# A change to a kernel

A Trainium2 kernel in raw Bass. Each change is traced through the code before it is run; then its result is given, and at the end why.

## The inputs

From the reference program:

~~~python
D_MODEL = 2048
BATCH = 1
SEQ = 256
DEPTH = 1
CHUNK = 64
MIX_WIDTH = D_MODEL
GLA_HEADS = 4
GLA_DV = MIX_WIDTH // 2 // GLA_HEADS
GLA_DK = GLA_DV // 2
GLA_GATE_RANK = 16
GLA_TAU = 16.0
RET_HEADS = 4
RET_DV = MIX_WIDTH // 2 // RET_HEADS
RET_DK = RET_DV
ROPE_BASE = 10000.0
PEER_HEADS = 8
PEER_NKEYS = 128
PEER_N = PEER_NKEYS * PEER_NKEYS
PEER_QDIM = 256
PEER_TOPK = 16
PEER_TOKEN_BLOCK = 128
LN_EPS = 1e-5
DEEPNORM_ALPHA = (2 * DEPTH) ** 0.25
DEEPNORM_BETA = (8 * DEPTH) ** -0.25
PROJ_SIZES = (GLA_HEADS * GLA_DK, GLA_HEADS * GLA_DK, GLA_HEADS * GLA_DV, GLA_HEADS * GLA_DV, GLA_GATE_RANK,
              RET_HEADS * RET_DK, RET_HEADS * RET_DK, RET_HEADS * RET_DV, RET_HEADS * RET_DV)
PROJ_COLS = sum(PROJ_SIZES)
VALUE_SLOTS = (2, 7)
kernel_name = "hybrid_gla_retention_peer_block"
_drawn_inputs = setup_inputs
def setup_inputs(seed: int = 0) -> dict:
    key = jax.random.key(seed)
    ks = jax.random.split(key, 16)
    f32 = jnp.float32
    def nrm(k, shape, scale):
        return jax.random.normal(k, shape, f32) * scale
    col_scale = jnp.concatenate([jnp.full((n,), DEEPNORM_BETA if i in VALUE_SLOTS else 1.0, f32)
                                 for i, n in enumerate(PROJ_SIZES)])
    return {
        "x": nrm(ks[0], (BATCH, SEQ, D_MODEL), 1.0),
        "w_in": nrm(ks[1], (DEPTH, D_MODEL, PROJ_COLS), D_MODEL ** -0.5) * col_scale,
        "w_gla_gate_up": nrm(ks[2], (DEPTH, GLA_GATE_RANK, GLA_HEADS * GLA_DK), GLA_GATE_RANK ** -0.5),
        "b_gla_gate": nrm(ks[3], (DEPTH, GLA_HEADS * GLA_DK), 0.1),
        "gla_norm_g": 1.0 + nrm(ks[4], (DEPTH, GLA_HEADS * GLA_DV), 0.02),
        "ret_norm_g": 1.0 + nrm(ks[5], (DEPTH, RET_HEADS * RET_DV), 0.02),
        "w_out": nrm(ks[6], (DEPTH, MIX_WIDTH, D_MODEL), MIX_WIDTH ** -0.5 * DEEPNORM_BETA),
        "ln1_g": 1.0 + nrm(ks[7], (DEPTH, D_MODEL), 0.02),
        "ln1_b": nrm(ks[8], (DEPTH, D_MODEL), 0.02),
        "w_peer_q": nrm(ks[9], (DEPTH, D_MODEL, PEER_HEADS * PEER_QDIM), D_MODEL ** -0.5),
        "peer_subkeys": nrm(ks[10], (DEPTH, PEER_HEADS, 2, PEER_NKEYS, PEER_QDIM // 2), (PEER_QDIM // 2) ** -0.5),
        "peer_u": nrm(ks[11], (DEPTH, PEER_N, D_MODEL), D_MODEL ** -0.5),
        "peer_v": nrm(ks[12], (DEPTH, PEER_N, D_MODEL), DEEPNORM_BETA),
        "ln2_g": 1.0 + nrm(ks[13], (DEPTH, D_MODEL), 0.02),
        "ln2_b": nrm(ks[14], (DEPTH, D_MODEL), 0.02),
    }
def setup_inputs(seed=0):
    import zlib
    import numpy as np
    out = dict(_drawn_inputs(seed))
    spreads = {}
    factors = {'gla_norm_g': 3.24, 'ret_norm_g': 3.302, 'ln2_g': 2.781, 'ln2_b': 2.788}
    for name, (base, spread) in spreads.items():
        noise = np.random.default_rng([zlib.crc32(name.encode()), seed]).standard_normal(out[name].shape)
        drawn = base * np.exp(spread * noise) if base else spread * noise
        out[name] = jnp.asarray(drawn.astype(out[name].dtype))
    for name, factor in factors.items():
        out[name] = (out[name] * factor).astype(out[name].dtype)
    return out
~~~

## The kernel

This version passes the check below. Parts that the changes do not touch are left out, as marked.

~~~python
import numpy as np
from contextlib import ExitStack
import concourse.bass as bass
from concourse import mybir
F32 = mybir.dt.float32
F32R = mybir.dt.float32r
U32 = mybir.dt.uint32
ALU = mybir.AluOpType
ACT = mybir.ActivationFunctionType
AX = mybir.AxisListType
P = 128
T, D = 256, 2048
TT, KT = T // P, D // P
CH = 64
NCH = T // CH
GH, GDK, GDV = 4, 128, 256
RH, RDK, RDV = 4, 256, 256
RANK = 16
PH, NK, TOPK = 8, 128, 16
COL = 512
EPS = 1e-5
ALPHA = 2 ** 0.25
LOW = -3.0e38
# ... lines 24 to 30 stand in the diff
S_PAIRS = P // S_PAIR
LN2_TURN = P // 4 - 1
UR = 6
U_UNROLL = 72
U_TWO = 48
A_END, V_END, B_END, O_END, Q_END = 6, 10, 14, 18, 22
STEPS = 8
VRING = 8
LEAD = 3
RING, HI_RING = 8, 4
LEVELS = 6
LOG_GAMMA = np.log(1.0 - 2.0 ** (-5.0 - np.arange(RH, dtype=np.float32))).astype(np.float32)
KEEP = {"ident": P, "iota": P}
MIX = {"cos": T, "sin": T, "scan": T, "masks": (LEVELS + 1) * P, "decay": 3 * RH * P}
def constants():
    c = {}
    c["ident"] = np.eye(P, dtype=np.float32)
    c["iota"] = np.broadcast_to(np.arange(P, dtype=np.float32), (P, P))
    half = RDK // 2
# ... lines 50 to 56 left out
    c["masks"] = np.concatenate([*masks, m == n], axis=1)
# ... lines 58 to 60 left out
    c["decay"] = np.concatenate([b for g in LOG_GAMMA for b in tiles(g)], axis=1)
    p = np.arange(P)
    c["tok"] = np.stack([p, p // 4 * (2 * P) + p % 4], axis=1)
    pack = lambda names: np.ascontiguousarray(np.concatenate([c[k].astype(np.float32) for k in names], axis=1))
    return pack([*KEEP, "tok"]), pack(MIX)
def build(nc, x, w_in, w_up, b_gate, gla_g, ret_g, w_out, ln1_g, ln1_b, w_q, subkeys, peer_u, peer_v,
          ln2_g, ln2_b, keep_c, mix_c, out):
    ctx = ExitStack()
    with ctx:
        sem = lambda name: ctx.enter_context(nc.semaphore(name))
        base = -(-nc.sbuf_base // 64) * 64
        K = 1024
        def at(name, off, shape, dt=F32):
            return nc.alloc_sbuf_tensor_at(name, shape, dt, offset=base + off)
        BIG, HT, WRK, CST = 0, 128 * K, 160 * K, 200 * K
        act_w = at("act_w", BIG, [P, 2, T // 4, P // 2, 4])
        xT = at("xT", HT, [P, 2, KT, T], F32R)
# ... lines 78 to 83 left out
        mixc = at("mixc", WRK, [P, sum(MIX.values())])
        x_sb = at("x_sb", WRK + 13 * K, [P, TT, D])
        o_sb = at("o_sb", WRK + 13 * K, [P, TT, D])
        gains = at("gains", BIG + 96 * K, [P, D])
# ... lines 88 to 90 left out
        wup = at("wup", WRK + 37 * K, [P, GH * GDK])
# ... lines 92 to 95 left out
        q_in = at("q_in", WRK + 29 * K, [P, 4, T])
        a_far = at("a_far", WRK + 33 * K, [P, GH, P])
        q_far = at("q_far", WRK + 35 * K, [P, GH, 4, CH])
# ... lines 99 to 103 left out
        ln1g_sb, ln1b_sb = at("ln1g_sb", BIG + 48 * K, [P, D]), at("ln1b_sb", BIG + 56 * K, [P, D])
        x_again = at("x_again", BIG + 112 * K, [P, TT, D])
        h1_rows = at("h1_rows", BIG + 112 * K, [P, TT, D])
        n_perm = at("n_perm", BIG + 80 * K, [P, TT, D])
# ... lines 108 to 120 left out
        u_raw = [at(f"u_raw{s}", off, [P, 4 * COL]) for s, off in enumerate((WRK, WRK + 8 * K, BIG + 64 * K))]
        u_t = at("u_t", WRK + 16 * K, [P, UR, 4 * P])
        u_lo = at("u_lo", WRK + 16 * K, [P, UR, 4 * P], F32R)
        u_hi = at("u_hi", WRK + 28 * K, [P, UR, 4 * P], F32R)
        hot_j = at("hot_j", CST, [P, 4, P])
        hot_i = at("hot_i", CST + 2560, [P, 4, P])
        pick_i = at("pick_i", CST + 4608, [P, T])
        far_act = at("far_act", CST + 5632, [P, 2, P])
        tok = at("tok", CST + 7680, [P, 2])
        pick_tmp = at("pick_tmp", BIG + 112 * K, [P, 4, P])
        pick_at = at("pick_at", BIG + 114 * K, [P, 2, P], U32)
        cross_sb = [at("cross_early", CST + 2560, [P, T]), at("cross_late", CST + 6656, [P, T])]
        HALF = D // 2
        v_raw = at("v_raw", WRK, [P, VRING, HALF])
        v_lo = at("v_lo", WRK, [P, VRING, HALF], F32R)
        v_hi = at("v_hi", HT, [P, 4, HALF], F32R)
        m_hi = at("m_hi", CST + 2560, [P, 2, T], F32R)
        m_lo = at("m_lo", CST, [P, 2, T], F32R)
        v_hi_end, v_hi_late = at("v_hi_end", HT + 16 * K, [P, 4, HALF], F32R), at("v_hi_late", BIG + 48 * K, [P, 4, HALF], F32R)
        m_hi4, m_lo4 = at("m_hi4", BIG + 8 * K, [P, 4, T], F32R), at("m_lo4", BIG + 12 * K, [P, 4, T], F32R)
        v_late_raw = at("v_late_raw", BIG + 32 * K, [P, 4, HALF])
        v_late_lo = at("v_late_lo", BIG + 32 * K, [P, 4, HALF], F32R)
        h1_again = at("h1_again", BIG + 16 * K, [P, TT, D])
# ... lines 144 to 151 stand in the diff
        NEAR = P * (P // 2) * P
        act_dram = nc.dram_tensor("act_dram", [2 * NEAR, 1], F32, kind="Internal").ap()
        act_near = act_dram[0:NEAR].rearrange("(j n) o -> j (n o)", j=P)
        act_far = act_dram[NEAR:2 * NEAR].rearrange("(i j t) o -> i j (t o)", j=P, t=P)
        at_dram = nc.dram_tensor("at_dram", [P, 2 * P], U32, kind="Internal").ap()
        gate_dram = nc.dram_tensor("gate_dram", [P, P], F32, kind="Internal").ap()
        def cols(tensor, table, name):
            off = 0
            for k, n in table.items():
                if k == name:
                    return tensor[:, off:off + n]
                off += n
        ident = cols(keepc, KEEP, "ident")
        iota = cols(keepc, KEEP, "iota")
        mc = lambda name: cols(mixc, MIX, name)
        bias4 = small[:, 0:4]
        stat6 = small[:, 8:8 + 96].rearrange("p (n s) -> p n s", s=6)
        mv = small[:, 104:136].rearrange("p (n s) -> p n s", s=2)
        rstd = small[:, 136:152]
        power = small[:, 152:168]
        var16 = small[:, 168:184]
        last_e = small[:, 184:200]
        shift = small[:, 184:186]
        gmax = small[:, 184:200]
        LOW_ROW = 32
        STACK = LOW_ROW + RANK
        wup_sb = wup[0:STACK, :]
        glrT = at("glrT", CST + 4608, [P, T])
        ps = ctx.enter_context(nc.psum_tensor("ps", [P, 8, 512], F32))
        def bank(i, n=1):
            return ps[:, i:i + n, :].rearrange("p a b -> p (a b)")
        lvl_x = bank(6, 2)
        iota_ps = bank(6)[:, 0:P]
        pick = bank(2, 2).rearrange("p (n a) -> p n a", a=TOPK)
        def tile_w(half, il):
# ... lines 187 to 192 stand in the diff
            return (4 * j + f) % UR
        keep_in, mix_in, glrw_in, wup_in = sem("keep_in"), sem("mix_in"), sem("glrw_in"), sem("wup_in")
        wup_zero, glr_half = sem("wup_zero"), sem("glr_half")
        x_in = [sem(f"x_in{i}") for i in range(4)]
        x_half, raw_half, hi_half, lo_half = sem("x_half"), sem("raw_half"), sem("hi_half"), sem("lo_half")
        raw_in = [sem(f"raw_in{i}") for i in range(RING)]
        step_free, hi_done, lo_done, acc_free = sem("step_free"), sem("hi_done"), sem("lo_done"), sem("acc_free")
        tr_done, tr_hi, tr_lo = sem("tr_done"), sem("tr_hi"), sem("tr_lo")
        glrw_hi, glrw_lo, glr_done, glrT_done, logit_done = (sem(n) for n in ("glrw_hi", "glrw_lo", "glr_done", "glrT_done", "logit_done"))
        logsig_act, b_done, decay_act, decay_d, decay_done = (sem(n) for n in ("logsig_act", "b_done", "decay_act", "decay_d", "decay_done"))
        lvl_diff, lvl_exp, lvl_ready, lvl_mm, lvl_acc = (sem(n) for n in ("lvl_diff", "lvl_exp", "lvl_ready", "lvl_mm", "lvl_acc"))
        far_sb, lvl_free, o_mm, o_norm = sem("far_sb"), sem("lvl_free"), sem("o_mm"), sem("o_norm")
        rot_done, rs_mm, ra_done, ro_mm, ro_norm = (sem(n) for n in ("rot_done", "rs_mm", "ra_done", "ro_mm", "ro_norm"))
        sig_done, stat_done, rstd_done, gains_in = (sem(n) for n in ("sig_done", "stat_done", "rstd_done", "gains_in"))
        x2_in, ln1_in, y_half, h1_out, h1_in, h1_made = (sem(n) for n in ("x2_in", "ln1_in", "y_half", "h1_out", "h1_in", "h1_made"))
        ln1_rows_in = sem("ln1_rows_in")
        n_block = sem("n_block")
        busy_rows = sem("busy_rows")
        sk_in, sk_mm, sk_sb, score_mm, score_sb = (sem(n) for n in ("sk_in", "sk_mm", "sk_sb", "score_mm", "score_sb"))
        soft_d, soft_e, ijg_done, ijg_mm, ijg_sb = (sem(n) for n in ("soft_d", "soft_e", "ijg_done", "ijg_mm", "ijg_sb"))
        u_in = [sem(f"u_in{s}") for s in range(3)]
        ut_done, uhi_done, ulo_done, uparts_free, gelu_done, gelu_free = (
            sem(n) for n in ("ut_done", "uhi_done", "ulo_done", "uparts_free", "gelu_done", "gelu_free"))
# ... lines 216 to 218 left out
        v_hi_done, m_hi_done, v_lo_done, v_free, sum_done = sem("v_hi_done"), sem("m_hi_done"), sem("v_lo_done"), sem("v_free"), sem("sum_done")
# ... lines 220 to 223 left out
        row_in = [sem(f"row_in{s}") for s in range(S_SLOTS)]
        row_added, far_added = sem("row_added"), sem("far_added")
        last_in, y_done, y_pool, out_done = sem("last_in"), sem("y_done"), sem("y_pool"), sem("out_done")
        v_late, late_hi, late_lo, mlo_done, bank_read, gain_ps, shift_ps, shift_done, n_done = (sem(n) for n in ("v_late", "late_hi", "late_lo", "mlo_done", "bank_read", "gain_ps", "shift_ps", "shift_done", "n_done"))
# ... lines 228 to 232 left out
        v_rows = peer_v[0].rearrange("(i j) d -> i j d", j=P)
        def raw_count(g):
            return 16 * (g + 1) if not isinstance(g, int) or g < O_END else 16 * O_END + 64 * (g + 1 - O_END)
# ... lines 236 to 241 left out
        def _(sp):
            def load_step(g, k, w, col):
                sp.wait_ge(step_free, STEPS * g + k + 1)
                sp.dma_start(raw[:, k, :].rearrange("p (k n) -> p k n", k=2), w_rows(w, k)[:, :, bass.ds(col, COL)]).then_inc(raw_in[k], 16)
# ... lines 246 to 271 left out
            for g in range(A_END, B_END):
# ... lines 273 to 281 left out
                if g == A_END + 2:
                    sp.wait_ge(lvl_acc, LEVELS)
                    sp.dma_start(gains[:, 0:D // 2], gla_g[0:1, :].to_broadcast([P, D // 2])).then_inc(gains_in, 16)
                    sp.dma_start(gains[:, D // 2:], ret_g[0:1, :].to_broadcast([P, D // 2])).then_inc(gains_in, 16)
            with sp.Fori(B_END, O_END - 1) as g:
                load(g, w_out[0], (g - B_END) * COL)
            half_row = lambda h: slice(h * HALF, (h + 1) * HALF)
            for k in range(STEPS):
                load_step(O_END - 1, k, w_out[0], (O_END - 1 - B_END) * COL)
                if k % 2:
                    dst, row, c = (ln1g_sb, ln1_g, half_row(k // 2)) if k < 4 else (ln1b_sb, ln1_b, half_row(k // 2 - 2))
                    sp.dma_start(dst[:, c], row[0:1, c].to_broadcast([P, HALF])).then_inc(ln1_rows_in, 16)
# ... lines 294 to 307 left out
            def load_u(i, s):
                for q in range(4):
                    sp.dma_start(u_raw[s][32 * q:32 * q + 32, :].rearrange("p (b d) -> p b d", b=4),
                                 u_rows[bass.ds(i, 1), q].rearrange("i l b d -> l (i b) d")).then_inc(u_in[s], 16)
# ... lines 312 to 323 left out
            def far_store(n, s):
                sp.wait_ge(far_done, n + 1)
                sp.dma_start(act_far[bass.ds(n, 1)].rearrange("i j t -> (i j) t"), far_act[:, s, :]).then_inc(far_out[s], 16)
# ... lines 327 to 335 left out
            sp.sem_inc(v_free, VRING)
            def load_v(i, s, freed=None):
                for h in range(2):
                    if freed is not None:
                        sp.wait_ge(v_free, freed + 2 * s + h + 1)
                    sp.dma_start(v_raw[:, 2 * s + h, :], v_rows[bass.ds(i, 1), :, half_row(h)].rearrange("i j d -> j (i d)")).then_inc(v_in[s], 16)
# ... lines 342 to 353 left out
            def beside(n):
                if n < 4:
                    sp.dma_start(v_late_raw[:, n, :], v_rows[P - 2 + n // 2][:, half_row(n % 2)]).then_inc(v_late, 16)
                elif n < 8:
                    a, c = n // 2 - 2, half_row(n % 2)
                    sp.dma_start(h1_again[:, a, c], h1_dram[a * P:(a + 1) * P, c]).then_inc(h1_in, 16)
                else:
                    sp.dma_start(ln2b_sb[:, half_row(n - 8)], ln2_b[0:1, half_row(n - 8)].to_broadcast([P, HALF])).then_inc(last_in, 16)
# ... lines 362 to 368 left out
            for ii in range(P // 4 - 3, P // 4):
                for s in range(4 if ii < P // 4 - 1 else 2):
                    load_v(ii * 4 + s, s, ii * 8)
                if ii == LN2_TURN:
                    sp.wait_ge(far_added, 1)
                    for h in range(2):
                        sp.dma_start(ln2g_sb[:, half_row(h)], ln2_g[0:1, half_row(h)].to_broadcast([P, HALF])).then_inc(last_in, 16)
            def store(a, b, done, n):
                c = slice(b * COL, (b + 1) * COL)
                sp.wait_ge(done, n)
                sp.dma_start(out[0, a * P:(a + 1) * P, c], h1_again[:, a, c]).then_inc(out_done, 16)
# ... lines 380 to 398 left out
        def _(act):
# ... lines 400 to 517 left out
            def gelu(ii, j, far):
                act.wait_ge(u_sum, ii * 6 + j + 1)
                z = u_bank(j)[:, 0:T]
                if far:
                    if not isinstance(ii, int) or ii * 6 + j >= P // 2 + 2:
                        act.wait_ge(far_out[j % 2], 16 * (ii * 3 + j // 2 - P // 4))
                    act.activation(far_act[:, j % 2, :], z[:, P:T], ACT.Gelu).then_inc(far_done, 1)
                act.activation(u_bank(j)[:, T:2 * T] if far else tile_w(0, ii * 6 + j), z if far else by_four(z), ACT.Gelu).then_inc(gelu_done, 1)
            def u_tile(ii, j, late=0, far=False):
# ... lines 527 to 529 left out
                gelu(ii, j - 2, far)
# ... lines 531 to 550 left out
            for i in range(U_TURN // 6 * 6, U_SPREAD + 2):
# ... lines 552 to 563 left out
            for j in range(6):
                u_tile(U_SPREAD // 6 + 1, j, 1, far=True)
# ... lines 566 to 570 left out
            with act.Fori(U_SPREAD // 6 + 2, P // 6) as ii:
                for j in range(6):
                    u_tile(ii, j, 1, far=True)
            u_tile(P // 6, 0, 1, far=True)
            u_tile(P // 6, 1, 1, far=True)
            cross(P // 6, 0, 1)
            gelu(P // 6, 0, True)
            def v_first(s):
# ... lines 579 to 581 left out
                act.wait_ge(spread_free, P - U_SPREAD)
# ... lines 583 to 590 left out
            def v_high(ii, s, half):
                act.wait_ge(v_in[s], ii * 32 + 32)
                act.wait_ge(v_free, ii * 8 + 2 * s + 5)
                act.activation(v_hi[:, 2 * (s % 2), :], v_raw[:, 2 * s, :], ACT.Copy).then_inc(v_hi_done, 1)
                act.wait_ge(v_free, ii * 8 + 2 * s + 6)
# ... lines 596 to 609 left out
            act.wait_ge(gelu_free, P - U_SPREAD)
            with act.Fori(P // 8, P // 4 - 2) as ii:
                for s in range(4):
                    v_high(ii, s, 1)
            for s in range(4):
                v_high(P // 4 - 2, s, 1)
                if s % 2 == 0:
                    v_high_late(s // 2)
            act.wait_ge(far_added, 1)
            for s in range(2):
                act.wait_ge(v_in[s], P // 4 * 32)
                act.activation(v_hi_end[:, 2 * s, :], v_raw[:, 2 * s, :], ACT.Copy).then_inc(v_hi_done, 1)
                m_high(m_hi4[:, s, :], P - 4 + s, 1, m_hi_done)
            for s in range(2):
                act.activation(v_hi_end[:, 2 * s + 1, :], v_raw[:, 2 * s + 1, :], ACT.Copy).then_inc(v_hi_done, 1)
            def last_scaled(a, b, n):
                act.wait_ge(shift_done, n)
                act.activation(h1_again[:, a, b * COL:(b + 1) * COL], h1_again[:, a, b * COL:(b + 1) * COL], ACT.Identity,
                               bias=shift[:, a:a + 1], scale=rstd[:, a:a + 1]).then_inc(n_done, 1)
            act.wait_ge(last_in, 64)
            for b in range(4):
                act.wait_ge(bank_read, b + 1)
# ... lines 632 to 639 stand in the diff
            for a in range(TT):
                dve.bn_stats(stat6[:, 4 * a + c, :], y[:, a, c * COL:(c + 1) * COL])
        def norm_apply(dve, o, gain, shift, a, done):
            dve.scalar_tensor_tensor(o, o, mv[:, a, 0:1], gain, ALU.subtract, ALU.mult)
            dve.drain()
            dve.scalar_tensor_tensor(o, o, rstd[:, a:a + 1], shift, ALU.mult, ALU.add).then_inc(done, 1)
        def part(row, f0, n):
            return row.rearrange("p (q f l) -> p q f l", q=4, f=KT)[:, :, f0:f0 + n, :]
        def turn_lo(dve, use, c):
            dve.wait_ge(tr_hi, use * 8 + c + 1)
            sl = slice(2 * c, 2 * c + 2)
            dve.tensor_tensor(xT_lo[:, sl, :].rearrange("p a b -> p (a b)"), bank(4 + c % 4),
                              xT_hi[:, sl, :].rearrange("p a b -> p (a b)").bitcast(F32), ALU.subtract).then_inc(tr_lo, 1)
        @block.vector
        def _(dve):
            def w_low(k, done):
                dve.tensor_tensor(w_lo[:, k, 0:COL], raw[:, k, 0:COL], w_hi[:, k, 0:COL].bitcast(F32), ALU.subtract).then_inc(done, 1)
            dve.memset(hot_j[:, 0:2, :], 1.0).then_inc(busy_rows, 1)
            dve.memset(power[:], -0.5)
# ... lines 659 to 669 left out
            dve.tensor_tensor(glrT[0:STACK, :], bank(4)[0:STACK, 0:T], glr_x[0:STACK, :], ALU.add).then_inc(glrT_done, 1)
# ... lines 671 to 673 left out
            for h in range(GH):
                dve.tensor_scalar(k_out[:, h, :], bank(5, 2)[:, h * T:(h + 1) * T], bias4[:, h:h + 1], 0.0, ALU.add, ALU.min)
# ... lines 676 to 679 left out
            for h in range(GH):
                dve.tensor_tensor_scan(b_cum[:, h, :], mc("scan"), k_out[:, h, :], 0.0, ALU.mult, ALU.add)
# ... lines 682 to 688 left out
            dve.tensor_scalar(gq, gq, float(np.float32(GDK ** -0.5)), None, ALU.mult)
# ... lines 690 to 716 left out
            def rotate(g):
# ... lines 718 to 728 left out
                dve.tensor_tensor(dst[:, :, 1, :], t2, rot_tmp[:, :, 1, :], ALU.add).then_inc(rot_done, 1)
# ... lines 730 to 759 left out
            for h in range(GH):
                dve.wait_ge(o_mm, h + 1)
                head_stats(h)
                c = slice(h * GDV, (h + 1) * GDV)
# ... lines 764 to 768 left out
            dve.scalar_tensor_tensor(v4, v4, EPS, mva[:, :, 0:4, 1], ALU.add, ALU.add).then_inc(stat_done, 1)
# ... lines 770 to 774 left out
            def ret_norm():
# ... lines 776 to 779 left out
                dve.tensor_scalar(pairs(var16)[:, :, 4:8], mva[:, :, 4:8, 1], EPS, None, ALU.add).then_inc(stat_done, 1)
                for h in range(RH):
                    c = slice(K + h * RDV, K + (h + 1) * RDV)
# ... lines 783 to 786 left out
            def mix_block(n):
# ... lines 788 to 793 left out
                for h in (2 * n, 2 * n + 1):
                    c = slice(h * GDV, (h + 1) * GDV)
# ... lines 796 to 808 left out
            for g in range(B_END, O_END - 1):
                c = slice((g - B_END) * COL, (g - B_END + 1) * COL)
                dve.wait_ge(step_free, used(g))
                dve.scalar_tensor_tensor(y_sb[:, :, c], x_again[:, :, c], float(ALPHA),
                                         ps[:, 2 * (g % 2):2 * (g % 2) + 2, :], ALU.mult, ALU.add).then_inc(acc_free, 1)
                dve.drain()
                stat_block(dve, y_sb, g - B_END)
            def y_last(a):
                g, c = O_END - 1, slice(3 * COL, 4 * COL)
                ins = dve.scalar_tensor_tensor(y_sb[:, a, c], x_again[:, a, c], float(ALPHA), ps[:, 2 * (g % 2) + a, :], ALU.mult, ALU.add)
# ... lines 819 to 825 left out
                dve.tensor_scalar(var16[:, a:a + 1], mv[:, a:a + 1, 1], EPS, None, ALU.add).then_inc(ln_stat, 1)
# ... lines 827 to 852 left out
            for a in range(TT):
                dve.tensor_tensor(h1_rows[:, a, :], h1_rows[:, a, :], ln1b_sb[:], ALU.add).then_inc(h1_made, 1)
            def u_quarter(ii, j, f, three=False):
                s = j % 3 if three else j % 2
                if f == 0:
                    if three:
                        before = 2 * (ii - 1) + j // 3 + 3 * (s < 2)
                    elif isinstance(ii, int) and ii == 0:
# ... lines 861 to 867 left out
            def route_best(stage, part):
# ... lines 869 to 882 left out
                elif stage == 3:
# ... lines 884 to 887 left out
                    for n in sums:
                        h = n % PH
                        dve.tensor_tensor(cand[:, n, :].rearrange("p (a b) -> p a b", a=TOPK),
                                          v[:, h, 0, :].unsqueeze(2).to_broadcast([P, TOPK, TOPK]),
                                          v[:, h, 1, :].unsqueeze(1).to_broadcast([P, TOPK, TOPK]), ALU.add)
# ... lines 893 to 914 left out
            def route_pick(s, a, stage, part):
# ... lines 916 to 925 left out
                else:
                    dve.tensor_reduce(ijg[:, s, a, h0 * TOPK:(h0 + 4) * TOPK], pick, AX.X, ALU.add).then_inc(ijg_done, 1)
            def route_gates():
                dve.wait_ge(soft_e, 1)
                dve.drain()
                dve.tensor_reduce(gmax[:], tops[:], AX.X, ALU.add)
# ... lines 932 to 941 left out
            def u_add(ii, j, late=0):
                dve.wait_ge(cross_done, ii * 6 + j + 1)
                z = u_bank(j)[:, 0:T]
                dve.tensor_tensor(z, z, cross_sb[late][:], ALU.add).then_inc(u_sum, 1)
# ... lines 946 to 961 left out
            def place_picks():
                i, j = ijg[:, 0, 1, :], ijg[:, 1, 1, :]
                near, far, later = (pick_tmp[:, n, :] for n in range(3))
                dve.wait_ge(tok_in, 16)
                dve.drain()
                dve.tensor_scalar(near, j, float(P * P // 2), tok[:, 1:2], ALU.mult, ALU.add)
                dve.tensor_scalar(far, i, float(P * P), tok[:, 0:1], ALU.mult, ALU.add)
                dve.tensor_scalar(later, i, float(P // 2), None, ALU.is_ge)
                dve.drain()
                dve.scalar_tensor_tensor(near, i, 4.0, near, ALU.mult, ALU.add)
                dve.scalar_tensor_tensor(far, j, float(P), far, ALU.mult, ALU.add)
                dve.scalar_tensor_tensor(pick_at[:, 1, :], i, float(P), j, ALU.mult, ALU.add)
                dve.drain()
                dve.tensor_tensor(far, far, near, ALU.subtract)
                dve.drain()
                dve.tensor_tensor(far, far, later, ALU.mult)
                dve.drain()
                dve.tensor_tensor(pick_at[:, 0, :], far, near, ALU.add).then_inc(picks_done, 1)
            place_picks()
            with dve.Fori(U_TURN // 6, U_SPREAD // 6) as ii:
# ... lines 982 to 986 left out
            for i in range(U_SPREAD // 6 * 6, U_SPREAD):
# ... lines 988 to 991 left out
            def hot_rows(q):
                if not isinstance(q, int) or q:
                    dve.wait_ge(spread_mm, q)
                dve.tensor_tensor(hot_j[:], iota.unsqueeze(1).to_broadcast([P, 4, P]),
                                  bank(4)[:, bass.ds(T + q * 4, 4)].unsqueeze(2).to_broadcast([P, 4, P]), ALU.is_equal)
            def hot_cols(q):
                for k in range(4):
                    t = bass.ds(q * 4 + k, 1)
                    ins = dve.tensor_scalar(hot_i[:, k, :], iota_ps, pick_i[:, t], bank(5)[:, t], ALU.is_equal, ALU.mult)
                ins.then_inc(hot_done, 1)
            def spread(q, r):
                dve.drain()
                dve.wait_ge(spread_mm, q + 1)
                g4 = act_w[:, :, bass.ds(q, 1)].rearrange("p h q i t -> p h (q i) t")
                dve.tensor_tensor(g4, g4, bank(2 + r).rearrange("p (t h i) -> p h i t", t=4, h=2), ALU.mult).then_inc(spread_free, 1)
            def weigh(ii, j):
# ... lines 1008 to 1011 left out
                dve.tensor_tensor(w, w, by_four(u_bank(j)[:, T:2 * T]), ALU.mult).then_inc(gelu_free, 1)
            def u_spread_tile(ii, j, spreads=True, weighs=True):
                q = ii * 6 + j - U_SPREAD
# ... lines 1015 to 1024 left out
                hot_cols(q)
            dve.wait_ge(ijg_sb, 1)
            for i in range(U_SPREAD, U_UNROLL):
                if i == U_SPREAD + 2:
                    dve.wait_ge(ones_done, 16)
                    dve.wait_ge(gelu_done, U_SPREAD)
                u_spread_tile(i // 6, i % 6, spreads=i > U_SPREAD + 1, weighs=i > U_SPREAD + 2)
            with dve.Fori(U_UNROLL // 6, 16) as ii:
                for j in range(6):
                    u_spread_tile(ii, j)
            dve.wait_ge(near_out, 64)
            with dve.Fori(16, P // 6) as ii:
                for j in range(6):
                    u_spread_tile(ii, j)
            for j in range(2):
                u_spread_tile(P // 6, j)
            weigh(P // 6, -1)
            spread(P - U_SPREAD - 2, 0)
            u_add(P // 6, 0, 1)
            spread(P - U_SPREAD - 1, 1)
# ... lines 1045 to 1053 stand in the diff
                k = slice(k, k + size) if isinstance(n, int) else bass.ds(k, size)
                dve.wait_ge(act_in[h], n * (16 * S_CHUNK[h]) + 16 * size)
                dve.tensor_tensor(sp_w[:, k], sp_w[:, k], sp_gate[:, k], ALU.mult)
            def m_low(ml, mh, i, half, done):
                dve.tensor_tensor(by_four(ml), tile_w(half, i - P // 2 * half), by_four(mh.bitcast(F32)), ALU.subtract).then_inc(done, 1)
            def v_low(ii, s, half, added=()):
                dve.wait_ge(v_hi_done, ii * 8 + 2 * s + 1)
                ins = dve.tensor_tensor(v_lo[:, 2 * s, :], v_raw[:, 2 * s, :], v_hi[:, 2 * (s % 2), :].bitcast(F32), ALU.subtract)
                if isinstance(ii, int) and ii == 0:
                    dve.wait_ge(m_hi_done, s + 1)
                    m_low(m_lo[:, s % 2, :], m_hi[:, s % 2, :], s, 0, v_lo_done)
                else:
                    ins.then_inc(v_lo_done, 1)
                for n, j in added:
                    row_add(n, j)
                dve.wait_ge(v_hi_done, ii * 8 + 2 * s + 2)
                dve.tensor_tensor(v_lo[:, 2 * s + 1, :], v_raw[:, 2 * s + 1, :], v_hi[:, 2 * (s % 2) + 1, :].bitcast(F32), ALU.subtract).then_inc(v_lo_done, 1)
            def v_low_late(t):
                dve.wait_ge(late_hi, 3 * t + 3)
                for h in range(2):
                    dve.tensor_tensor(v_late_lo[:, 2 * t + h, :], v_late_raw[:, 2 * t + h, :], v_hi_late[:, 2 * t + h, :].bitcast(F32), ALU.subtract)
                m_low(m_lo4[:, 2 + t, :], m_hi4[:, 2 + t, :], P - 2 + t, 1, late_lo)
            v_low(0, 0, 0)
            u_add(P // 6, 1, 1)
# ... lines 1078 to 1084 stand in the diff
            def v_low_added(n, h, half):
                weights(n, h, S_CHUNK[h])
                for s in range(4):
                    v_low(S_FIRST + n * 2 + h, s, half, added=[(n, h * S_CHUNK[0] + c) for c in range(S_CHUNK[h]) if c * 4 // S_CHUNK[h] == s])
            for half in range(2):
                with dve.Fori(half * (S_PAIRS // 2), (half + 1) * (S_PAIRS // 2)) as n:
                    for h in range(2):
                        v_low_added(n, h, half)
            weights(S_PAIRS, 0, P - S_PAIRS * S_PAIR)
            for s in range(4):
                v_low(P // 4 - 2, s, 1, added=[(S_PAIRS, s)] if s < P - S_PAIRS * S_PAIR else ())
                if s == 1:
# ... lines 1097 to 1103 stand in the diff
                dve.wait_ge(v_hi_done, 2 * (P - 4) + 2 * h + s + 1)
                return dve.tensor_tensor(v_lo[:, 2 * s + h, :], v_raw[:, 2 * s + h, :], v_hi_end[:, 2 * s + h, :].bitcast(F32), ALU.subtract)
            for s in range(2):
                low_end(0, s)
                dve.wait_ge(m_hi_done, P - 4 + s + 1)
                m_low(m_lo4[:, s, :], m_hi4[:, s, :], P - 4 + s, 1, v_lo_done)
            for s in range(2):
                low_end(1, s).then_inc(v_lo_done, 1)
# ... lines 1112 to 1122 stand in the diff
                dve.drain()
                dve.bn_aggr(mv[:, a, :], stat6[:, 4 * a:4 * a + 4, :])
                dve.drain()
                dve.tensor_scalar(var16[:, a:a + 1], mv[:, a:a + 1, 1], EPS, None, ALU.add).then_inc(ln_stat, 1)
            def last_shift(a):
                dve.wait_ge(ln_rstd, 3 + a)
                dve.scalar_tensor_tensor(shift[:, a:a + 1], mv[:, a, 0:1], -1.0, rstd[:, a:a + 1], ALU.mult, ALU.mult).then_inc(shift_done, 1)
            def last_apply(a, b):
# ... lines 1131 to 1139 stand in the diff
            last_moments(0)
            last_bank(1, 0)
            last_shift(0)
# ... lines 1143 to 1149 stand in the diff
                last_apply(1, b)
        @block.gpsimd
        def _(pool):
            def lo_steps(g, ks):
                for k in ks:
                    pool.wait_ge(hi_done, STEPS * g + k + 1)
                    pool.tensor_tensor(w_lo[:, k, :], raw[:, k, :], w_hi[:, k % HI_RING, :].bitcast(F32), ALU.subtract).then_inc(lo_done, 1)
            def ln_power(n, c):
                pool.wait_ge(ln_stat, n)
                pool.tensor_tensor(rstd[:, c], var16[:, c], power[:, c], ALU.pow).then_inc(ln_rstd, 1)
            def head_power(n):
                pool.wait_ge(stat_done, n + 1)
                half = lambda t: t.rearrange("p (a h) -> p a h", a=TT)[:, :, 4 * n:4 * n + 4]
                pool.tensor_tensor(half(rstd), half(var16), half(power), ALU.pow).then_inc(rstd_done, 1)
            for k in range(2):
                pool.wait_ge(hi_done, k + 1)
                pool.tensor_tensor(w_lo[:, k, COL:2 * COL], raw[:, k, COL:2 * COL], w_hi[:, k, COL:2 * COL].bitcast(F32), ALU.subtract).then_inc(lo_done, 1)
            lo_steps(0, range(2, STEPS))
            with pool.Fori(1, V_END) as g:
# ... lines 1169 to 1179 left out
            for a in range(TT):
                ln_power(1 + a, slice(a, a + 1))
            pool.wait_ge(n_block, 10)
            lo_steps(O_END, range(2, STEPS))
            with pool.Fori(O_END + 1, Q_END) as g:
                lo_steps(g, range(STEPS))
            def u_low(ii, n):
                r = n % UR
                pool.wait_ge(uhi_done, ii * 24 + n + 1)
                pool.tensor_tensor(u_lo[:, r, :], u_t[:, r, :], u_hi[:, r, :].bitcast(F32), ALU.subtract).then_inc(ulo_done, 1)
            with pool.Fori(0, P // 6) as ii:
                for n in range(24):
                    u_low(ii, n)
            for n in range(8):
                u_low(P // 6, n)
            def act_gather(k):
                n, j = divmod(k, S_PAIR)
                h = j // S_CHUNK[0]
                if n and j in (0, S_CHUNK[0]):
                    pool.wait_ge(act_in[h], 16 * S_CHUNK[h] * n)
                pool.indirect_dma_start(sp_w[:, k:k + 1], None, act_dram, bass.IndirectOffsetOnAxis(ap=sp_at[:, 0, k:k + 1], axis=0)).then_inc(act_in[h], 16)
# ... lines 1201 to 1211 stand in the diff
            pool.wait_ge(near_out, 64)
            pool.wait_ge(picks_in, 16)
            pool.wait_ge(uparts_free, UR + 4 * P)
            for k in range(S_SLOTS):
                row_gather(k)
            for s in range(2):
                pool.wait_ge(far_out[s], 16 * P // 4)
            pool.dma_start(sp_gate[:], gate_dram).then_inc(gate_in, 16)
            for k in range(S_PAIR):
                act_gather(k)
            def add_tile(k):
                n, j = divmod(k, S_PAIR)
                h = j // S_CHUNK[0]
                return 4 * (S_FIRST + 2 * n + h) + (j - h * S_CHUNK[0]) * 4 // S_CHUNK[h]
            def m_low(i):
                pool.wait_ge(m_hi_done, i + 1)
                pool.tensor_tensor(by_four(m_lo[:, i % 2, :]), tile_w(i // (P // 2), i % (P // 2)), by_four(m_hi[:, i % 2, :].bitcast(F32)), ALU.subtract).then_inc(mlo_done, 1)
            k = S_SLOTS
            for i in range(4, P - 4):
                m_low(i)
                while k < P and add_tile(k - S_SLOTS) < i:
                    row_gather(k)
                    if k - S_SLOTS + S_PAIR < P:
                        act_gather(k - S_SLOTS + S_PAIR)
                    k += 1
            def last_rest(a, b, n):
                o, c = h1_again[:, a, b * COL:(b + 1) * COL], slice(b * COL, (b + 1) * COL)
# ... lines 1239 to 1241 left out
                pool.tensor_tensor(o, o, ln2b_sb[:, c], ALU.add).then_inc(y_pool, 1)
            ln_power(3, slice(0, 1))
            last_rest(0, 2, 1)
            ln_power(4, slice(1, 2))
# ... lines 1246 to 1248 left out
        def _(pe):
# ... lines 1250 to 1269 left out
            def steps_n(g, ks=range(STEPS), between=None):
                for k in ks:
# ... lines 1272 to 1277 left out
                    for kt in (2 * k, 2 * k + 1):
# ... lines 1279 to 1282 left out
                        for n in range(4):
                            c = slice(kt % 2 * COL + n * P, kt % 2 * COL + (n + 1) * P)
# ... lines 1285 to 1288 left out
            def steps_t(g, ks=range(STEPS)):
                for k in ks:
# ... lines 1291 to 1293 left out
                    for kt in (2 * k, 2 * k + 1):
                        c = slice(kt % 2 * COL, (kt % 2 + 1) * COL)
                        for a in range(TT):
                            t = slice(a * P, (a + 1) * P)
# ... lines 1298 to 1375 left out
            def head_out(h, near, far, ret):
# ... lines 1377 to 1380 left out
                return pe.matmul(o[1], far(h), v[0], start=False, stop=True)
# ... lines 1382 to 1428 left out
            for a in range(TT):
                for k in (STEPS - 2, STEPS - 1):
                    for kt in (2 * k, 2 * k + 1):
                        c, t = slice(kt % 2 * COL, (kt % 2 + 1) * COL), slice(a * P, (a + 1) * P)
# ... lines 1433 to 1469 left out
            def u_tile(ii, j, begun=True, spreads=False, first=False, weighed=True):
                i = ii * 6 + j
                if spreads and weighed:
                    pe.wait_ge(gelu_free, i - U_SPREAD - 2)
# ... lines 1474 to 1476 left out
                for f in range(4):
                    if spreads and f == 1:
                        spread(i - U_SPREAD, j % 2, first)
                    pe.wait_ge(ulo_done, ii * 24 + 4 * j + f + 1)
                    r = slot(j, f)
                    for k in range(4):
                        c = slice(k * P, (k + 1) * P)
# ... lines 1484 to 1501 left out
                for a in range(TT):
                    o = (s * TT + a) * P
                    ins = pe.transpose(bank(4, 2)[:, o:o + P], ijg[:, s, a, :], ident)
            ins.then_inc(ijg_mm, 1)
            for i in range(U_TURN, U_SPREAD):
                u_tile(i // 6, i % 6)
            for i in range(U_SPREAD, U_UNROLL):
                u_tile(i // 6, i % 6, spreads=True, first=i < U_SPREAD + 2, weighed=i > U_SPREAD + 2)
            with pe.Fori(U_UNROLL // 6, P // 6) as ii:
                for j in range(6):
                    u_tile(ii, j, spreads=True)
            for j in range(2):
                u_tile(P // 6, j, spreads=True)
            def v_products(s, h, a, start=False, last=False, stop=False, cs=range(2)):
                t = slice(a * P, (a + 1) * P)
                if last:
                    mh, ml, n = m_hi4[:, s, t], m_lo4[:, s, t], 2 * (s % 2) + h
                    vh, vl = (v_hi_end[:, n, :], v_lo[:, n, :]) if s < 2 else (v_hi_late[:, n, :], v_late_lo[:, n, :])
                else:
# ... lines 1521 to 1549 stand in the diff
                v_tile(i, i)
            with pe.Fori(1, P // 4 - 1) as ii:
# ... lines 1552 to 1558 stand in the diff
                        elif a == 0 and b % 2 == 0 and s < 2:
                            pe.wait_ge(v_lo_done, 2 * (P - 4) + b + s + 1)
                        ins = v_products(s, b // 2, a, last=True, stop=s == 1, cs=(b % 2,))
                    ins.then_inc(sum_done, 1)
_INS = ["x", "w_in", "w_gla_gate_up", "b_gla_gate", "gla_norm_g", "ret_norm_g", "w_out", "ln1_g", "ln1_b",
        "w_peer_q", "peer_subkeys", "peer_u", "peer_v", "ln2_g", "ln2_b"]
def kernel(**inputs):
    import concourse.bacc as bacc
    from concourse.bass_utils import run_bass_kernel_spmd
    nc = bacc.Bacc("TRN2", target_bir_lowering=False, num_devices=1)
    keep_c, mix_c = constants()
    arrays, args = {}, []
    for name, a in [(n, inputs[n]) for n in _INS] + [("keep_c", keep_c), ("mix_c", mix_c)]:
        a = np.ascontiguousarray(a)
        arrays[f"in_{name}"] = a
        args.append(nc.dram_tensor(f"in_{name}", a.shape, mybir.dt.from_np(a.dtype), kind="ExternalInput").ap())
    args.append(nc.dram_tensor("out_0", (1, T, D), F32, kind="ExternalOutput").ap())
    build(nc, *args)
    r = run_bass_kernel_spmd(nc, [arrays], core_ids=[0])
    return r.results[0]["out_0"]
~~~

## The check

Each version is built for the chip and then run in the instruction-level simulator with its race detector on. The run must end, and the outputs must be finite and agree with the reference within bounds. A version can fail by a data race, a semaphore race, a deadlock, NaN or inf, wrong values, a read of memory that it has not written, or a refusal by the build. The simulator fills memory that was never written with NaN and refuses most reads of bytes that still belong to an earlier tile.

## Change 1, to the kernel above

~~~diff
--- before.py
+++ after.py
@@ -24,7 +24,7 @@
 GQ, GV, GLR = 0, 1024, 3072
 RQ, RV = GLR + RANK, GLR + RANK + 2048
 U_PICK, U_TURN, U_SPREAD = 25, 51, 64
-FAR = 768
+FAR = 1024
 S_CHUNK, S_FIRST = (5, 4), 2
 S_PAIR = sum(S_CHUNK)
 S_SLOTS = S_CHUNK[0]
@@ -144,8 +144,7 @@
         sp_at = at("sp_at", CST + 4608, [P, 2, P], U32)
         sp_gate = at("sp_gate", CST + 5632, [P, P])
         sp_w = at("sp_w", CST + 6144, [P, P])
-        sp_rows = at("sp_rows", HT + 16 * K, [P, S_SLOTS, FAR])
-        far_sum = at("far_sum", WRK + 32 * K, [P, FAR])
+        sp_rows = [at(f"sp_rows{s}", HT + (16 + 4 * s) * K if s < 4 else WRK + 32 * K, [P, FAR]) for s in range(S_SLOTS)]
         ln2g_sb = at("ln2g_sb", WRK + 32 * K, [P, D])
         ln2b_sb = at("ln2b_sb", BIG, [P, D])
         h1_dram = nc.dram_tensor("h1_dram", [T, D], F32, kind="Internal").ap()
@@ -187,6 +186,7 @@
             return act_w[:, half, :, bass.ds(il, 1), :].rearrange("p q o t -> p q (o t)")
         def by_four(row):
             return row.rearrange("p (q t) -> p q t", t=4)
+        far_sum = bank(6, 2)
         def u_bank(i):
             return bank((0, 1, 7)[i % 3])
         def slot(j, f):
@@ -632,8 +632,9 @@
                 act.activation(bank(b), ln2g_sb[:, b * COL:(b + 1) * COL], ACT.Copy).then_inc(gain_ps, 1)
             for b in (2, 3):
                 last_scaled(0, b, 1)
-            for b in range(3):
-                act.wait_ge(bank_read, 5 + b)
+            for b in (2, 0, 1):
+                if b < 2:
+                    act.wait_ge(bank_read, 5 + b)
                 act.activation(bank(4 + b), ln2b_sb[:, b * COL:(b + 1) * COL], ACT.Copy).then_inc(shift_ps, 1)
             last_scaled(1, 3, 2)
         def stat_block(dve, y, c):
@@ -1045,9 +1046,11 @@
             weigh(P // 6, 0)
             def row_add(n, j):
                 c, k = j % S_SLOTS, n * S_PAIR + j
-                dve.drain()
+                if j in (0, S_CHUNK[0]):
+                    dve.drain()
+                dve.wait_ge(row_added, k + 1)
                 dve.wait_ge(row_in[c], (n * 2 + j // S_SLOTS) * 16 + 16 if c < S_CHUNK[1] else n * 16 + 16)
-                dve.scalar_tensor_tensor(far_sum[:], sp_rows[:, c, :], sp_w[:, slice(k, k + 1) if isinstance(n, int) else bass.ds(k, 1)], far_sum[:],
+                dve.scalar_tensor_tensor(far_sum, sp_rows[c][:], sp_w[:, slice(k, k + 1) if isinstance(n, int) else bass.ds(k, 1)], far_sum,
                                          ALU.mult, ALU.add).then_inc(row_added, 1)
             def weights(n, h, size):
                 k = n * S_PAIR + h * S_CHUNK[0]
@@ -1078,7 +1081,7 @@
             weigh(P // 6, 1)
             for s in range(1, 4):
                 v_low(0, s, 0)
-            dve.memset(far_sum[:], 0.0)
+            dve.memset(far_sum, 0.0).then_inc(row_added, 1)
             dve.wait_ge(gate_in, 16)
             for s in range(4):
                 v_low(1, s, 0)
@@ -1097,7 +1100,7 @@
                     dve.wait_ge(h1_in, 64)
                     dve.drain()
                     far = h1_again[:, 1, D - FAR:]
-                    dve.scalar_tensor_tensor(far, far, float(ALPHA), far_sum[:], ALU.mult, ALU.add).then_inc(far_added, 1)
+                    dve.scalar_tensor_tensor(far, far, float(ALPHA), far_sum, ALU.mult, ALU.add).then_inc(far_added, 1)
                 if s % 2 == 0:
                     v_low_late(s // 2)
             def low_end(h, s):
@@ -1112,11 +1115,9 @@
             dve.wait_ge(last_in, 64)
             def last_bank(a, b):
                 c = slice(b * COL, (b + 1) * COL)
-                if (a, b) != (1, 3):
+                if a == 0 or b < 2:
                     dve.wait_ge(sum_done, 4 * a + b + 1)
-                    n = HALF - FAR if (a, b) == (1, 2) else COL
-                    o = h1_again[:, a, b * COL:b * COL + n]
-                    dve.scalar_tensor_tensor(o, o, float(ALPHA), bank(4 * a + b)[:, 0:n], ALU.mult, ALU.add).then_inc(bank_read, 1)
+                    dve.scalar_tensor_tensor(h1_again[:, a, c], h1_again[:, a, c], float(ALPHA), bank(4 * a + b), ALU.mult, ALU.add).then_inc(bank_read, 1)
                 dve.drain()
                 dve.bn_stats(stat6[:, 4 * a + b, :], h1_again[:, a, c])
             def last_moments(a):
@@ -1131,9 +1132,10 @@
                 c = slice(b * COL, (b + 1) * COL)
                 dve.wait_ge(gain_ps, b + 1)
                 if a:
-                    dve.wait_ge(shift_ps, b + 1)
+                    dve.wait_ge(shift_ps, 3)
                 norm_apply(dve, h1_again[:, a, c], bank(b), bank(4 + b) if a else ln2b_sb[:, c], a, y_done)
             dve.memset(power[:], -0.5)
+            last_bank(1, 2)
             last_bank(1, 3)
             for b in range(4):
                 last_bank(0, b)
@@ -1143,7 +1145,6 @@
             last_apply(0, 0)
             last_bank(1, 1)
             last_apply(0, 1)
-            last_bank(1, 2)
             last_moments(1)
             last_shift(1)
             for b in range(3):
@@ -1201,11 +1202,11 @@
             def row_gather(k):
                 n, j = divmod(k, S_PAIR)
                 if j >= S_SLOTS:
-                    pool.wait_ge(row_added, k - S_SLOTS + 1)
+                    pool.wait_ge(row_added, k - S_SLOTS + 2)
                 elif n:
-                    pool.wait_ge(row_added, k - S_CHUNK[1] + 1)
+                    pool.wait_ge(row_added, k - S_CHUNK[1] + 2)
                 c = j % S_SLOTS
-                pool.indirect_dma_start(sp_rows[:, c, :], None, peer_v[0], bass.IndirectOffsetOnAxis(ap=sp_at[:, 1, k:k + 1], axis=0), element_offset=D - FAR).then_inc(row_in[c], 16)
+                pool.indirect_dma_start(sp_rows[c][:], None, peer_v[0], bass.IndirectOffsetOnAxis(ap=sp_at[:, 1, k:k + 1], axis=0), element_offset=D - FAR).then_inc(row_in[c], 16)
             pool.wait_ge(spread_mm, P - U_SPREAD)
             pool.wait_ge(hot_done, P - U_SPREAD)
             pool.dma_start(sp_at[:].rearrange("p s k -> p (s k)"), at_dram).then_inc(picks_in, 16)
@@ -1521,29 +1522,25 @@
                     mh, ml = m_hi[:, s % 2, t], m_lo[:, s % 2, t]
                     vh, vl = v_hi[:, 2 * (s % 2) + h, :], v_lo[:, 2 * s + h, :]
                 for p, (m, v) in enumerate(((mh, vh), (mh, vl), (ml, vh))):
-                    for c in cs if (a, h) != (1, 1) else (0,):
-                        n = COL if (a, h) != (1, 1) else HALF - FAR
-                        ins = pe.matmul(bank(4 * a + 2 * h + c)[:, 0:n], m, v[:, c * COL:c * COL + n], start=start and p == 0, stop=stop and p == 2)
+                    for c in cs:
+                        ins = pe.matmul(bank(4 * a + 2 * h + c), m, v[:, c * COL:(c + 1) * COL], start=start and p == 0, stop=stop and p == 2)
                 return ins
             def v_begin():
                 pe.wait_ge(gelu_free, P - U_SPREAD - 2)
-                for a in (1, 0):
-                    if a == 0:
-                        pe.wait_ge(gelu_free, P - U_SPREAD)
-                    for h in range(2):
-                        if a:
-                            pe.wait_ge(v_lo_done, h + 1)
-                        ins = v_products(0, h, a, start=True)
-                        if a == 0:
-                            ins.then_inc(v_free, 1)
+                pe.wait_ge(v_lo_done, 1)
+                v_products(0, 0, 1, start=True)
+                pe.wait_ge(gelu_free, P - U_SPREAD)
+                v_products(0, 0, 0, start=True).then_inc(v_free, 1)
+                pe.wait_ge(v_lo_done, 2)
+                v_products(0, 1, 0, start=True).then_inc(v_free, 1)
             def v_tile(i, s):
                 if not isinstance(i, int):
                     pe.wait_ge(mlo_done, i - 3)
-                for h in range(2):
-                    pe.wait_ge(v_lo_done, 2 * i + h + 1)
-                    for a in range(TT):
-                        ins = v_products(s, h, a)
-                    ins.then_inc(v_free, 1)
+                pe.wait_ge(v_lo_done, 2 * i + 1)
+                v_products(s, 0, 0)
+                v_products(s, 0, 1).then_inc(v_free, 1)
+                pe.wait_ge(v_lo_done, 2 * i + 2)
+                v_products(s, 1, 0).then_inc(v_free, 1)
             pe.wait_ge(spread_free, P - U_SPREAD)
             v_begin()
             for i in range(1, 4):
@@ -1552,7 +1549,7 @@
                 for s in range(4):
                     v_tile(ii * 4 + s, s)
             for a in range(TT):
-                for b in range(4 - a):
+                for b in range(4 - 2 * a):
                     for s in (2, 3, 0, 1):
                         if a == b == 0 and s >= 2:
                             pe.wait_ge(late_lo, s - 1)
~~~

### Trace

1. Hunks, in order.
- `FAR` goes from 768 to 1024.
- `sp_rows` becomes five [P, 1024] tensors, four at HT+16K..32K and one at WRK+32K. The SBUF `far_sum` goes.
- `far_sum = bank(6, 2)`, that is PSUM banks 6 and 7.
- ACT copies ln2b blocks in the order 2, 0, 1, with no `bank_read` wait for block 2.
- `row_add` drains only at j = 0 and 5, and waits on `row_added`.
- The memset increments `row_added`.
- The far add reads PSUM.
- `last_bank(1, 2)` no longer reads a bank and moves first. `last_apply(1, b)` waits `shift_ps` 3.
- `row_gather` waits go up by one.
- PE drops the products for a=1, h=1. `v_begin` and `v_tile` are rewritten, and the final loop is `range(4 - 2 * a)`.

2. SBUF placement. Does a new row slot land on live bytes? Slots 0..3 fill HT+16K..32K; five slots of 768 filled HT+16K..31K before. The extra KiB is the end of `xT` (2·16·256·4 = 32 KiB), the last k-tile of its second half. Gathers start after `pool.wait_ge(uparts_free, UR + 4 * P)` = 518, which is 6 plus four quarters for each of 128 u tiles. That matches the count of all u products, the readers of `xT`; the increment itself is left out. `v_hi_end` reuses HT+16K only after ACT's `act.wait_ge(far_added, 1)`.

3. Slot 4 is WRK+32K..36K. `v_raw` is 8·1024·4 = 32 KiB and ends exactly at WRK+32K. `u_hi` spans WRK+28K..40K, so it overlaps, and the gather k=4 now writes there earlier than the old memset did. The same `uparts_free` wait precedes it. Pool's own `u_low` reads feed `ulo_done`, which PE awaits before the products, so reads by both engines precede the gather. Later `ln2g_sb` at WRK+32K is loaded after `sp.wait_ge(far_added, 1)`, after the last row is read.

4. Banks 6 and 7 as an accumulator: who else is in them? `u_bank` puts tile 125 (j=5) in bank 7; tiles 126 and 127 use banks 0 and 1. Tile 125 is finished by `weigh(P // 6, -1)` on DVE itself. Bank 6 holds `iota_ps`, read by DVE's `hot_cols`, whose last call is earlier in DVE's program. The memset follows `u_add(P // 6, 1, 1)`, which waits `cross_done` 128, and `weigh(P // 6, 1)`. Any cross or transpose work for the last tile has therefore ended, wherever its left-out bank is. The old PE code wrote bank 6 at `v_begin`, an earlier point than this memset.

5. Does PE still write these banks? `bank(4 * a + 2 * h + c)` reaches 6 only with a=1, h=1. `v_begin` calls (h,a) = (0,1), (0,0), (1,0); `v_tile` calls (0,0), (0,1), (1,0). The final loop for a=1 has b = 0, 1, so h = 0. Banks 0 to 5 only. ACT's next write to bank 6 is the ln2b copy for b=2, which follows ACT's `far_added` wait, which DVE's far read raises. No second engine is in either bank during the adds.

6. Operand legality. The add takes SBUF rows, an SBUF [P,1] scalar and one PSUM tensor, and writes fp32 PSUM. The Trainium skill allows at most one tensor input from PSUM for VectorE, not counting pointer scalars, and 4-byte writes. All operands start at partition 0. The far add also has one PSUM input.

7. Are the removed drains needed? The accumulation is a chain. The memset raises `row_added` to 1; add k waits k+1 and raises it to k+2. For k=0: waits 1, leaves 2. For n=7, j=3, k=66: waits 67, which is add 65's completion. For k=127: waits 128, leaves 129. Each add thus sees its predecessor's completed write. The scalar `sp_w` comes from `weights(n, h, size)`, just before j=0 (h=0) or j=5 (h=1); those two adds drain, and later adds of the group follow that drain. For the tail n=14, j=0 drains and j=1 follows. A drain stands before the far read.

8. Gather reuse. For j ≥ 5 the slot's previous user is k-5, whose completion is count k-3 = `k - S_SLOTS + 2`. For j < 4 with n ≥ 1 the previous user is k-4, count k-2 = `k - S_CHUNK[1] + 2`. For j=4 it is k-9, covered by k-2. The case k=5 waits 2, which is add 0 done. No wait exceeds what earlier adds deliver: gather k needs adds up to k-4 at most.

9. PE order and possible deadlock. `v_begin` waits `v_lo_done` 1, uses banks 4 and 5, then `gelu_free` 64, then banks 0 and 1, then `v_lo_done` 2. DVE runs `v_low(0, 0, 0)`, giving both increments, then `u_add` and `weigh`, giving the last `gelu_free`, with no PE product from h=1 needed between. `spread_free` 64 was awaited before banks 2 and 3 are written. `v_free` still rises twice a tile, once after both a for h=0 and once after the only h=1 product. PE matmuls complete in program order, so each count releases operands fully read. `m_hi`'s second token half is last read in h=0, before the h=1 count.

10. Accumulation flags. Banks 0 to 5 each get `start=True` on the first product. Banks 6 and 7 have no matmul group left. Vector writes ignore the written bits and vector reads return the data, so the memset zero is a valid base.

11. Values. `D - FAR` = 1024 gives columns 1024..2047 of token half a=1 to the gathered path, the whole of a=1, h=1. The gather offset is 1024. `h1_again[:, 1, 1024:]` receives ALPHA·h1 + far_sum once, and `last_bank` skips scaling for b = 2, 3. No column is added twice or missed.

12. End counts. PE raises `sum_done` 4+2 = 6; DVE waits 1..4, 5, 6. `bank_read` goes to 4 from a=0 and 6 from (1,0), (1,1). ACT waits 1..4, then 5 and 6 for blocks 0 and 1. `shift_ps` reaches 3, and with the reordered copies the wait for 3 covers all blocks. Is there a cycle? ACT's `last_scaled(0, b, 1)` needs `last_shift(0)`, which needs only (0,b), (1,0) and the pool power; none needs `shift_ps`. `last_bank(1, 2)` drains before `bn_stats`, behind the far write on the same engine.

13. Weighing. The riskiest accesses are the early gather into WRK+32K, closed by `uparts_free`, and the PSUM accumulator, closed by `cross_done` and DVE's drains at its start and by `far_added` at its end. Left-out lines concern only the increment of `uparts_free`, whose total agrees with the printed wait. No race, stall or value fault was found, so a pass is forecast.

Verdict before the run: it passes the check (chance of passing: 88 in 100).

### Result

The version passed the check. It also gave the right result on a Trainium2 chip.

## Why change 1 passed

A near version failed with a data race:

~~~text
RaceCondition: Single-core race (core 0)
READ(sp_w_126) without proper synchronization with prior op WRITE(sp_w_126) which is DVE instruction #1608, but this READ is only synchronized with DVE instructions through #1604.
Prior Instruction I-6332 : DVE TensorTensor out=[dt.float32@sp_w_126_set:R[DVE_tmp_6337][[128, 128], [1, 5]]] in=[dt.float32@sp_w_126_set:R[DVE_tmp_6337][[128, 128], [1, 5]], dt.float32@sp_gate_125_set:R[DVE_tmp_6339][[128, 128], [1, 5]]] op=AluOpType.mult 
[cut]
~~~

From that version to this one:

~~~diff
--- before.py
+++ after.py
@@ -1047,4 +1047,6 @@
             def row_add(n, j):
                 c, k = j % S_SLOTS, n * S_PAIR + j
+                if j in (0, S_CHUNK[0]):
+                    dve.drain()
                 dve.wait_ge(row_added, k + 1)
                 dve.wait_ge(row_in[c], (n * 2 + j // S_SLOTS) * 16 + 16 if c < S_CHUNK[1] else n * 16 + 16)
~~~

The easiest place to break is the reduced drain in `row_add`. The change no longer drains before every add. The `far_sum` chain is instead ordered by `dve.wait_ge(row_added, k + 1)`, with the memset supplying the first count.

At the first add after each `weights` call, that semaphore says nothing about `sp_w`. `weights` multiplies it with no increment, and the increment that the next add waits for, from the preceding add or at k = 0 from the memset, comes before that multiply. The line that orders the scalar is `if j in (0, S_CHUNK[0]): dve.drain()`, at the first add after each `weights` call.

The near version lacks exactly those two lines. Its message names the `sp_w` multiply, five columns wide, so an h = 0 chunk, as DVE #1608; the read is synchronized only through #1604. The message as cut does not print the reader; it is likely the add at j = 0, whose `row_added` wait reaches only the previous add or, at k = 0, the memset.

The deciding rule comes from the message: a same-engine read needs a wait or drain that covers the write. The VectorE page also says a same-engine read-after-write is unsafe without help, yet it measured that one intervening DVE op removes the stale read. The first `v_low` subtraction stands between here, so page and checker differ; no chip run of the near version is shown.

From `v_begin` on, PE is kept out of banks 6 and 7 by the dropped a = 1, h = 1 products.

The trace in hindsight. The forecast was right. Step 7 decided it: it separated the `row_added` chain from the `sp_w` scalar and placed the drains at j = 0 and j = 5, which is what the near version lacked. Its counts hold: k = 66 waits 67, and k = 127 waits 128 and leaves 129.

Step 13 is false in "Left-out lines concern only the increment of `uparts_free`": step 4 also relied on a "left-out bank" for the last tile's cross work. Step 13 ranked the gather and the PSUM accumulator as riskiest and did not list the `sp_w` read.

Steps 2, 3 and 4 rested partly on left-out lines; the passing run found no race there, and the chip run gave the right result.

To carry over. When drains between same-engine adds are replaced by a semaphore chain on the accumulator, check every other operand written on that engine, such as a scalar from a multiply that increments nothing, for its own wait or drain.
